# A change to a kernel

A Trainium2 kernel in raw Bass. Each change is traced through the code before it is run; then its result is given, and at the end why.

## The inputs

From the reference program:

~~~python
D_MODEL = 1024
BATCH = 1
SEQ = 512
DEPTH = 1
N_BRANCH = 4
MIX = D_MODEL // 4
ML_HEADS = 4
ML_DH = MIX // ML_HEADS
ML_CHUNK = 64
GLA_HEADS = 4
GLA_DH = MIX // GLA_HEADS
GLA_RANK = 16
GLA_TAU = 16.0
GLA_CHUNK = 16
CONF_WIDTH = 31
SC_WIDTH = 3
FFN_WIDTH = 3
FFN_HIDDEN = ((8 * D_MODEL // 3 + 255) // 256) * 256
EPS = 1e-6
IN_SPLITS = (
    ("ml_q", MIX), ("ml_k", MIX), ("ml_v", MIX), ("ml_o", MIX),
    ("ml_i", ML_HEADS), ("ml_f", ML_HEADS),
    ("gla_q", MIX), ("gla_k", MIX), ("gla_v", MIX), ("gla_r", MIX), ("gla_a", GLA_RANK),
    ("conf", 2 * MIX),
    ("sc", 3 * MIX),
    ("gate", N_BRANCH * D_MODEL),
)
IN_WIDTH = sum(w for _, w in IN_SPLITS)
POOL_WIDTH = D_MODEL // 2
POOL_GROUPS = 4
POOL_GROUP_DIM = POOL_WIDTH // POOL_GROUPS
POOL_WINDOWS = (2, 4, 8, 16)
N_HEADS = 8
HEAD_DIM = 64
ATTN_WIDTH = N_HEADS * HEAD_DIM
ROT_DIM = HEAD_DIM // 4
ROPE_THETA = 500000.0
IDX_HEADS = 8
IDX_DIM = 64
TOPK_MAX = 256
Q_BLOCK = 128
def setup_inputs(seed=0):
    out = dict(first_inputs(seed))
    for name, value in second_inputs(seed + 1).items():
        if name != "x":
            out[name + "_2"] = value
    return out
def setup_inputs(seed=0):
    import zlib
    import numpy as np
    out = dict(_drawn_inputs(seed))
    spreads = {}
    factors = {'tm_post_g': 3.066,
     'cm_post_g': 3.112,
     'ml_i_bias': 64.0,
     'ml_norm_g': 7.443,
     'gla_a_bias': 6.866,
     'gla_norm_g': 6.089,
     'conf_dw_b': 8.0,
     'conf_ln_g': 6.412,
     'conf_ln_b': 34.152,
     'conf_out_b': 25.09,
     'merge_gate_b': 8.0,
     'conv_b_2': 4.422,
     'norm_mix_g_2': 2.955,
     'norm_ffn_g_2': 3.384}
    for name, (base, spread) in spreads.items():
        noise = np.random.default_rng([zlib.crc32(name.encode()), seed]).standard_normal(out[name].shape)
        drawn = base * np.exp(spread * noise) if base else spread * noise
        out[name] = __import__('jax').numpy.asarray(drawn.astype(out[name].dtype))
    for name, factor in factors.items():
        out[name] = (out[name] * factor).astype(out[name].dtype)
    return out
~~~

## The kernel

This version passes the check below. Parts that the changes do not touch are left out, as marked.

~~~python
import numpy as np
import concourse.bass as bass
from concourse import mybir
from contextlib import ExitStack
FP32 = mybir.dt.float32
F32R = mybir.dt.float32r
U32 = mybir.dt.uint32
ALU = mybir.AluOpType
ACT = mybir.ActivationFunctionType
AX = mybir.AxisListType
P = 128
D = 1024
# ... lines 13 to 17 left out
HD = 64
# ... lines 19 to 32 left out
ADA_SUMMED = 6
# ... lines 34 to 54 left out
CONSTS = [("ident", P), ("ones_d", P), ("ones_head", P), ("ones_mix", P), ("causal_st", P), ("causal_qk", P),
# ... lines 56 to 64 left out
def shape_constants():
# ... lines 66 to 72 left out
    put("ones_d", np.full((P, P), 1.0 / D))
# ... lines 74 to 95 left out
        self.bank, self.n, self.full = bank, n, None
# ... lines 97 to 118 left out
def program(nc, A, out):
    ctx = ExitStack()
    with ctx:
# ... lines 122 to 124 left out
        def sem(name):
            if name not in sems:
                sems[name] = ctx.enter_context(nc.semaphore(name))
            return sems[name]
# ... lines 129 to 148 left out
        bank = [ctx.enter_context(nc.psum_tensor(f"bank{b}", [P, 512], FP32)) for b in range(8)]
# ... lines 150 to 158 left out
        def const(name):
            at, n = CONST_AT[name]
            return cst[:, at:at + n]
# ... lines 162 to 164 left out
        ident = const("ident")
# ... lines 166 to 170 left out
        R = 2 * KT * S
# ... lines 172 to 219 left out
        x_sq, x1_sq, y1_rows = area(R, KT, S), area(0, KT, S), area(KT * S, TT, D)
        rows_of = lambda name: y1_rows if name == "wo" else y_rows
# ... lines 222 to 229 left out
        hi_done = sem("w_hi_done")
# ... lines 231 to 255 left out
        U, unit = {}, 0
        for name, n in [("sc", 3), ("conf", 2), ("ifa", 1), ("ml", 4), ("gate3", 4), ("y3", 1), ("gla", 4),
                        ("gate2", 4), ("y2", 1), ("gate0", 4), ("y0", 1), ("gate1", 4), ("y1", 1),
                        ("wo", 4), ("up1", FT), ("down1", FT // 2),
# ... lines 260 to 279 left out
        HALF = S // 2
        OUT_ORDER = [(d, 4 * b + c) for b in range(2) for d in (2, 3) for c in range(4)]
        TURN_BEHIND, MEAN_BEHIND = (2, 5), (3, 5)
        def half_of(b):
            return slice(b * HALF, (b + 1) * HALF)
        tiles, T = Tiles(), {}
# ... lines 286 to 328 left out
        for b in (7, 6, 5, 4, 0, 1, 2, 3):
            take("wo", (b,))
        for b in (7, 6, 5, 4):
            take("res1", (b,))
        take("ss2", HOLD)
        for b in (6, 0, 1, 6):
            take("res1", (b,))
        take("ss2", HOLD)
        for b in (5, 4, 2, 3):
            take("up1", (b,), 1, FT // 2)
# ... lines 339 to 369 left out
        for name, per, step in [(n, 2, 1) for n in ("sc", "conf", "ml", "gla", "gate0", "gate1", "gate2", "gate3", "q", "k",
                                                    "v", "iq", "gp", "ga", "wo2")] + \
                [("up1", 2, 2), ("up2", 2, 2), ("ifa", 1, 1), ("ikw", 1, 1), ("yp", 4, 1), ("ya", 4, 1)] + \
# ... lines 373 to 377 left out
        T["wo"][KT - 1].full = (w_used, U["wo"] + 4, 0)
        for m in range(2):
            T["pool"][2 + m].full = (w_used, U["pool"] + m + 1, 0)
        for k, t in enumerate(T["ss2"] + T["ss4"] + T["ss5"]):
# ... lines 382 to 391 left out
        def _(sp):
# ... lines 393 to 452 left out
            for k in range(4):
                row_unit(U["wo"] + k, A["w_o"][0], k * 2 * P)
            ffn_units("1", A["ffn_w_up"][0], A["ffn_w_down"][0])
            def rows_between(name, X, gather):
                for half in range(2):
                    for hh in range(2):
                        rows = X[hh * HD + half * 8:hh * HD + half * 8 + 8]
                        at = half * HD + hh * 32
                        if name == "ik":
                            if gather:
                                dst, src = turned[name][at:at + 32, :], rows.unsqueeze(1).broadcast_to([8, 4, S])
                            else:
                                dst, src = rows, turned[name][at:at + 32:4, :]
                        else:
                            dst, src = (turned[name][at:at + 32, :], rows) if gather else (rows, turned[name][at:at + 32, :])
                        sp.dma_start(dst, src).then_inc(sem(f"{name}_{'out' if gather else 'back'}"), 16)
            def rotary_out(name, X, last):
                wait_read(sp, last)
# ... lines 471 to 509 left out
        def _(pool):
# ... lines 511 to 523 left out
            def lo(u):
                pool.wait_ge(hi_done, u + 1)
                pool.tensor_tensor(w_lo[u % 2][:, :], raw[u % 2][:, :], w_hi[u % 2][:, :].bitcast(FP32), ALU.subtract)\
                    .then_inc(parted[u % 2], 1)
# ... lines 528 to 535 left out
            for n in range(MT * TT):
# ... lines 537 to 539 left out
                for hh in range(2):
                    h = 2 * t + hh
                    pool.tensor_tensor(tbuf[:, hh, :].rearrange("p (c d) -> p c d", c=CPT),
                                       gl_v[:, j, h * HD:(h + 1) * HD].unsqueeze(1).broadcast_to([P, CPT, HD]),
                                       const("chunk_of").unsqueeze(2).broadcast_to([P, CPT, HD]), ALU.mult)\
                        .then_inc(sem("gl_placed"), 1)
            lo(U["y2"])
            lo(U["wo"] + 2)
# ... lines 548 to 558 left out
            def conv1_done(k, part, i):
                wait_read(pool, T["up1"][2 * k + part], i)
# ... lines 561 to 587 left out
        def _(act):
# ... lines 589 to 786 left out
            log_and_exp()
            gla_squares(1)
            rsqrt(T["gl_ms"][1])
            split(U["y2"] + 1)
            act.wait_ge(w_used, U["y2"] + 1)
            for k in range(2):
                y_split(gl_k[:, k, :], 2 + k, 5 + k)
            def ada_more(b, c):
                for n in ADA_LOADED.get((b, c), ()):
                    if n >= 12:
                        act.wait_ge(sem("ada_turned"), n - 3)
                    ada_load(act, n)
            for b, used in ((0, "y2"), (1, "y0")):
                for c in range(4):
                    gate_step(f"gate{b}", c, b * KT, U[f"gate{b}"] + c, used)
                    ada_more(b, c)
                split(U[f"y{b}"] + 1)
                ada_more(b, 4)
            def merged_hi(n, cs=range(KT)):
                for c in cs:
                    act.wait_ge(sem("added"), KT * n + c + 1)
                    act.activation(h_hi[:, c, :], merged[:, c, :], ACT.Copy).then_inc(sem("h_hi"), 1)
            def summed_square(n, src):
                return act.activation(squared[:, n, :], src, ACT.Square)
            log_and_exp()
            merged_hi(2, range(4))
            y_sums, y_factor = fin_s[:, 0:2 * TT], fin_s[:, 2 * TT:3 * TT]
            def row_square(name, n):
                t = T[name][n]
                wait_full(act, t)
                act.activation(sq[:, n % 2, :], bank[t.bank][:, :], ACT.Square, accum_out=y_sums[:, n:n + 1]).then_inc(sem(f"{name}_sq"), 1)
            def row_factor(name, tt):
                r = y_factor[:, tt:tt + 1]
                act.wait_ge(sem(f"{name}_summed"), tt + 1)
                ch.link(act.activation(r, r, ACT.Ln, scale=1.0 / D, bias=eps))
                act.activation(r, r, ACT.Exp, scale=-0.5).then_inc(sem(f"{name}_rms"), 1)
            def row_scaled(name, tt):
                t = T[name][2 * tt]
                act.wait_ge(sem(f"{name}_rms"), tt + 1)
                release(act.activation(rows_of(name)[:, tt, 0:S], bank[t.bank][:, :], ACT.Copy, scale=y_factor[:, tt:tt + 1]), t)
            def rows(name, tt):
                row_square(name, 2 * tt)
                row_square(name, 2 * tt + 1)
                row_factor(name, tt)
            def x1_square(b, cs):
                for c in cs:
                    act.wait_ge(sem("x_ready"), KT + KT * b + c + 2)
                    act.activation(x1_sq[:, c:c + 2, half_of(b)], x[:, c:c + 2, half_of(b)], ACT.Square).then_inc(sem("x1_sq"), 1)
            def half_rsqrt(b):
                t, tok = T["ss2"][b], half_of(b)
                wait_full(act, t)
                ch.link(act.activation(rstd[:, tok], bank[t.bank][:, 0:HALF], ACT.Ln, bias=eps))
                release(act.activation(rstd[:, tok], rstd[:, tok], ACT.Exp, scale=-0.5), t)
            def ffn_hi(b, cs):
                for c in cs:
                    hn[0] += 1
                    act.wait_ge(sem("h_t"), hn[0])
                    act.activation(h_hi[:, c, half_of(b)], h_t[:, c % 4, :], ACT.Identity, bias=mod[:, 3 * KT + c:3 * KT + c + 1])\
                       .then_inc(sem("h_hi"), 1)
            def ffn_hi_pair(b, c):
                hn[0] += 2
                act.wait_ge(sem("h_t"), hn[0])
                for n in (c, c + 1):
                    kw = dict(scale=gain[:, 2, n:n + 1], bias=mod[:, 3 * KT + n:3 * KT + n + 1])
                    act.activation(h_32[:, n % 4, :], h_t[:, n % 4, :], ACT.Identity, **kw)
                    act.activation(h_hi[:, n, half_of(b)], h_t[:, n % 4, :], ACT.Identity, **kw).then_inc(sem("h_hi"), 1)
            split(U["wo"] + 1)
            merged_hi(2, range(4, KT))
            for k in (1, 2):
                split(U["wo"] + k + 1)
            rows("wo", 0)
            rows("wo", 1)
            row_scaled("wo", 1)
            act.wait_ge(w_used, U["y1"] + 1)
            act.wait_ge(loaded[1], loaded_at(U["up1"] + 1))
# ... lines 862 to 871 stand in the diff
            row_factor("wo", 3)
            ffn_hi(0, (2,))
            row_scaled("wo", 2)
            ffn_hi(0, (3,))
            row_scaled("wo", 3)
            for c in (4, 6):
                ffn_hi_pair(0, c)
# ... lines 879 to 887 stand in the diff
                def part_hi(d, i=0):
                    act.wait_ge(sem("hid" + n), 2 * d + 3 + i * 2)
                    if d >= 2:
                        act.wait_ge(w_used, down + d - 1 + i)
                    k = 2 * (d % 2)
                    act.activation(y_hi[:, k:k + 2, :].rearrange("p a b -> p (a b)"), work[:, bass.ds(i * (2 * S) + d * 2 * S, 2 * S)],
                                   ACT.Copy).then_inc(sem("down_hi" + n), 1)
                def up_units(i, last=False, begun=False):
                    if begun:
                        split(up + 2)
                    for k in range(2):
                        if not begun:
                            split(up + k + 1, i * 2, 2)
                        if last:
                            part_hi(k)
                        act.wait_ge(sem("hid" + n), i * 2 + 1)
                        for part in range(2):
                            t = T["up" + n][2 * k + part]
                            if deferred:
                                wait_read(act, t, i)
                                src = scaled[:, k, part, :]
                            else:
                                wait_full(act, t, i)
                                src = bank[t.bank][:, :]
                            at = COLUMN[taps[2]] + part * FT + k
                            kw = {}
                            if bias:
                                kw["bias"] = par[:, bass.ds(i * 2 + (COLUMN[bias] + part * FT + k), 1)]
                            act.activation(cbuf[:, k, part, :], src, ACT.Identity,
                                           scale=par[:, bass.ds(i * 2 + at, 1)], **kw).then_inc(sem("center" + n), 1)
                        if deferred:
                            act.wait_ge(sem("conv2"), i * 4 + (2 * k + 1))
                        else:
                            wait_read(act, T["up" + n][2 * k], i)
                        act.activation(cbuf[:, k, 0, :], cbuf[:, k, 0, :], ACT.Silu).then_inc(sem("silu" + n), 1)
                up_units(0, begun=True)
                with act.Fori(1, FT // 2 - 1) as i:
                    up_units(i)
                up_units(FT // 2 - 1, last=True)
                split(down + 1)
                split(down + 2)
                part_hi(2)
                with act.Fori(0, 4) as i:
                    for d in (2, 3):
                        split(down + d + 1, i * 2, 2)
                        part_hi(d + 1, i * 2)
                if down + FT // 2 < N_UNITS:
                    split(down + FT // 2)
            ffn("1", ("ffn_dw_w/0", "ffn_dw_w/1", "ffn_dw_w/2"), None)
            log_and_exp()
            def mixed_hi(b, cs):
                for c in cs:
                    act.wait_ge(sem("x_ready"), 3 * KT + KT * b + c + 1)
                    act.activation(h_hi[:, c, half_of(b)], x[:, c, half_of(b)], ACT.Identity, scale=col("norm_mix_g_2", c))\
                       .then_inc(sem("h_hi"), 1)
            def x_square(b, cs):
                for c in cs:
                    act.activation(x_sq[:, c:c + 2, half_of(b)], x[:, c:c + 2, half_of(b)], ACT.Square).then_inc(sem("x_sq"), 1)
            for tt in range(TT - 1):
                rows("down1", tt)
            row_square("down1", 2 * TT - 2)
            mixed_hi(0, (0, 1, 2))
            row_square("down1", 2 * TT - 1)
            mixed_hi(0, (3,))
            row_factor("down1", TT - 1)
            row_scaled("down1", TT - 1)
            mixed_hi(0, (4,))
            split(U["pool"] + 1)
            mixed_hi(0, (5,))
            x_square(0, (0, 2))
            mixed_hi(0, (6, 7))
            x_square(0, (4, 6))
            for c in range(0, KT, 2):
                mixed_hi(1, (c, c + 1))
                x_square(1, (c,))
# ... lines 963 to 1105 left out
        def _(pe):
            def weights_ready(u, i=0):
                pe.wait_ge(parted[u % 2], u // 2 + 1 + i)
            def three(dst, u, at, n, hi, lo, first, last, onto=False):
# ... lines 1110 to 1112 left out
                return pe.matmul(dst, w_lo[s][:, at:at + n], hi, start=False, stop=last, skip_group_check=onto)
            def three_of(dst, w_h, w_l, at, n, hi, lo, first, last, onto=False):
# ... lines 1115 to 1118 left out
                return pe.matmul(dst, w_l, hi, start=False, stop=last, skip_group_check=onto)
            def three_v(dst, u, at, n, hi, lo, first, last, onto=False):
# ... lines 1121 to 1123 left out
                return pe.matmul(dst, hi, w_lo[s][:, at:at + n], start=False, stop=last, skip_group_check=onto)
# ... lines 1125 to 1133 left out
            def column_unit(u, tl, kt=KT, hi=h_hi, lo=h_lo, j=0, rows=P, fresh=False, at=0):
                weights_ready(u, j)
                C = UNIT // kt
                for n, t in enumerate(tl):
                    wait_free(pe, t, j)
                    for k in range(kt):
                        if fresh and n == 0:
                            pe.wait_ge(sem("h_ready"), hseen[0] + k + 1)
                        mm = three(bank[t.bank][0:rows, :], u, k * C + (at + n) * P, rows, hi[:, k, :], lo[:, k, :], k == 0, k == kt - 1)
# ... lines 1143 to 1145 left out
            def fresh_units(u, tl, ks, first):
                for k in ks:
# ... lines 1148 to 1188 left out
            def mean_of_sum(t, parts, there=()):
                wait_free(pe, t)
                for n, src in enumerate(parts):
                    if there:
                        pe.wait_ge(*there[n])
                    mm = pe.matmul(bank[t.bank][:, :], const("ones_d"), src, start=n == 0, stop=n == len(parts) - 1)
# ... lines 1195 to 1234 left out
            done(pe.matmul(bank[t.bank][:, :], const("ones_d"), tbuf[:, 0, :], start=True, stop=True), t)
# ... lines 1236 to 1260 left out
            def conformer_mean(t, src, there):
                wait_free(pe, t)
                for c in range(MT):
                    pe.wait_ge(there, c + 1)
                    mm = pe.matmul(bank[t.bank][:, :], const("ones_mix"), src[:, c, :], start=c == 0, stop=c == MT - 1)
# ... lines 1266 to 1269 left out
            def ml_spread(h):
                t = T["ml_d"][h]
                wait_free(pe, t)
                done(pe.matmul(bank[t.bank][:, :], const("sel")[0:MH, h * P:(h + 1) * P], ml_nm[0:MH, :], start=True, stop=True), t)
# ... lines 1274 to 1339 left out
            def gla_scores(n):
                c, hh = divmod(n, 2)
                rows, t = slice(hh * HD, (hh + 1) * HD), T["gl_a"][n]
                wait_free(pe, t)
                pe.wait_ge(sem("gl_ks"), c + 1)
                for j in range(TT):
                    mm = pe.matmul(bank[t.bank][:, j * P:(j + 1) * P], gl_k[rows, c, j * P:(j + 1) * P],
                                   gl_q[rows, c, j * P:(j + 1) * P], start=True, stop=True)
                done(mm, t)
            def gla_within(n):
                c, hh = divmod(n, 2)
                rows, o = slice(hh * HD, (hh + 1) * HD), T["gl_o"][c]
                wait_read(pe, T["gl_a"][n])
                for j in range(TT):
                    mm = pe.matmul(bank[o.bank][rows, j * P:(j + 1) * P], gl_v[:, j, n * HD:(n + 1) * HD], gl_at[:, j, :],
                                   start=j == 0, stop=False, skip_group_check=True)
                mm.then_inc(sem("gl_at_used"), 1)
            def gla_before(c):
                o = T["gl_o"][c]
                pe.wait_ge(sem("gl_state"), c + 1)
                for k in range(1, NC):
                    for hh in range(2):
                        rows = slice(hh * HD, (hh + 1) * HD)
                        mm = pe.matmul(bank[o.bank][rows, k * GC:(k + 1) * GC], gl_u[rows, :, k - 1], gl_q[rows, c, k * GC:(k + 1) * GC],
                                       start=False, stop=k == NC - 1, skip_group_check=True)
                return mm
            def gla_result(c, tile):
                gla_scores(2 * c)
                gla_scores(2 * c + 1)
                column_part("gate2", tile, 0, 4)
                wait_free(pe, T["gl_o"][c])
                gla_within(2 * c)
                column_part("gate2", tile, 4, KT)
                gla_within(2 * c + 1)
                done(gla_before(c), T["gl_o"][c])
            def gla_mean_square(c):
                wait_read(pe, T["gl_o"][c])
                t = T["gl_ms"][c]
                wait_free(pe, t)
                done(pe.matmul(bank[t.bank][:, :], const("ones_head"), gl_sq, start=True, stop=True), t)
            for c in range(MT):
                wait_read(pe, T["gl_kdT"][c])
            for n in range(TT):
                gla_states(n)
            gla_result(0, 4)
            gla_states(TT)
            gla_mean_square(0)
            for n in range(TT + 1, 2 * TT):
                gla_states(n)
            gla_result(1, 7)
            gla_mean_square(1)
            branch_unit("y2", 2, 4)
            for k in range(2):
                for c in range(4):
                    column_unit(U[f"gate{k}"] + c, T[f"gate{k}"][2 * c:2 * c + 2])
                    for p in ADA_TURNED.get((k, c), ()):
                        ada_columns(T["ada1"][0], p, 8)
                branch_unit(f"y{k}", 2 * k, 6 + 2 * k)
                for p in ADA_TURNED[(k, 4)]:
                    ada_columns(T["ada1"][0], p, 8)
            def out_part(d, c):
                u, t = U["wo"] + d, T["wo"][c]
                tt, half = divmod(c, 2)
                if d == 0:
                    wait_free(pe, t)
                for q in range(2):
                    k = 2 * d + q
                    pe.wait_ge(sem("h_ready"), hseen[0] + k + 1)
                    mm = three_v(bank[t.bank][:, :], u, q * D + half * S, S, h_hi[:, k, tt * P:(tt + 1) * P], h_lo[:, k, tt * P:(tt + 1) * P],
                                 k == 0, k == KT - 1)
                if d == 3:
                    done(mm, t)
                return mm
            def rows_turned(name, res, b, ns=range(4)):
                for i in ns:
                    if i == ns[0]:
                        for n in range(4 * b, 4 * b + 4):
                            wait_read(pe, T[name][n])
                    t = T[res][4 * b + i]
                    wait_free(pe, t)
                    for c in (2 * i, 2 * i + 1):
                        for m in range(2):
                            at = (c % 2) * HALF + m * P
# ... lines 1423 to 1433 stand in the diff
                for c in range(KT):
                    mm = out_part(d, c)
                mm.then_inc(w_used, 1)
            weights_ready(U["wo"] + 2)
            for d, c in OUT_ORDER:
                if (d, c) == (3, 0):
                    weights_ready(U["wo"] + 3)
                mm = out_part(d, c)
                if (d, c) == (2, KT - 1):
                    mm.then_inc(w_used, 1)
                if (d, c) == TURN_BEHIND:
                    rows_turned("wo", "res1", 0)
                if (d, c) == MEAN_BEHIND:
                    half_mean(0)
            hseen[0] += KT
            def ffn(n, behind=None):
                up, down = U["up" + n], U["down" + n]
                def up_part(b, m, ks):
                    weights_ready(up + m)
                    for k in ks:
                        pe.wait_ge(sem("h_ready"), hseen[0] + KT * b + k + 1)
                        for part in range(2):
                            t = T["up1"][2 * m + part]
                            if b == 0 and k == 0:
                                wait_free(pe, t)
                            hi, lo = (y_hi, y_lo) if m else (w_hi[up % 2], w_lo[up % 2])
                            mm = three_of(bank[t.bank][:, half_of(b)], hi, lo, k * 256 + part * P, P, h_hi[:, k, half_of(b)], h_lo[:, k, half_of(b)],
                                          b == 0 and k == 0, b == 1 and k == KT - 1, True)
                            if b == 1 and k == KT - 1:
                                done(mm, t)
                if n == "1":
                    up_part(0, 0, range(4))
                    rows_turned("wo", "res1", 1)
                    up_part(0, 1, range(4))
                    up_part(0, 0, range(4, KT))
                    up_part(0, 1, range(4, 6))
                    half_mean(1)
                    for p in range(20, 24):
                        ada_columns(T["ada2"][0], p, 20)
                    up_part(0, 1, range(6, KT))
                    for m in range(2):
                        up_part(1, m, range(KT))
                    hseen[0] += 2 * KT
                else:
                    fresh_unit(up, T["up2"][0:2])
                    pe.wait_ge(sem("sq_added"), 6)
                    pe.wait_ge(sem("x5_sq"), 8)
                    mean_of_sum(T["ss5"][0], (acc, squared[:, KT - 1, :]))
                    column_unit(up + 1, T["up2"][2:4])
                with pe.Fori(1, FT // 2) as i:
                    for k in range(2):
                        column_unit(up + k, T["up" + n][2 * k:2 * k + 2], j=i)
                def down_unit(d, i=0, first=False, last=False, behind=None):
                    u = down + d
                    weights_ready(u, i)
                    pe.wait_ge(sem("down_lo" + n), d + 1 + i * 2)
                    onto = n == "2"
                    if first and onto:
                        pe.wait_ge(sem("x_ready"), 6 * KT)
                    for c, t in enumerate(T["down" + n]):
                        tt, half = divmod(c, 2)
                        tok = slice(tt * P, (tt + 1) * P)
                        if first:
                            wait_free(pe, t)
                        if first and onto:
                            for m in range(4):
                                pe.matmul(bank[t.bank][:, m * P:(m + 1) * P], x[:, 4 * half + m, tok], ident, start=m == 0, stop=False,
                                          is_transpose=True, skip_group_check=True)
                        for q in range(2):
                            k = 2 * (d % 2) + q
                            mm = three_v(bank[t.bank][:, :], u, q * D + half * S, S, y_hi[:, k, tok], y_lo[:, k, tok],
                                         first and q == 0 and not onto, last and q == 1, onto)
                        if last:
                            done(mm, t)
                        if behind:
                            behind(c)
                    if not last:
# ... lines 1511 to 1516 left out
                down_unit(10, last=True, behind=behind)
# ... lines 1518 to 1521 left out
            def pool_part(b, k, m):
# ... lines 1523 to 1526 left out
                for n in range(2):
                    mm = three(bank[t.bank][:, half_of(n)], u, k * 256 + n * P, P, h_hi[:, k, half_of(b)], h_lo[:, k, half_of(b)],
# ... lines 1529 to 1542 left out
            for ks in (range(4), range(4, KT)):
                for m in range(2):
                    for k in ks:
# ... lines 1546 to 1551 left out
            for tt in range(TT):
                mm = pe.matmul(bank[t.bank][:, tt:tt + 1], x_sq[:, 0, tt * P:(tt + 1) * P], const("ones_d")[:, 0:1], start=True, stop=True)
# ... lines 1554 to 1572 left out
            column_unit(U["ikw"], T["ikw"], rows=P)
# ... lines 1574 to 1667 left out
        def _(dve):
            ch = Chain(dve, "dve_step")
            def lo(u, i=0):
                dve.wait_ge(hi_done, u + 1 + i)
                dve.tensor_tensor(w_lo[u % 2][:, :], raw[u % 2][:, :], w_hi[u % 2][:, :].bitcast(FP32), ALU.subtract)\
                   .then_inc(parted[u % 2], 1)
# ... lines 1674 to 1699 left out
            def ada_sum(n, unit):
# ... lines 1701 to 1703 left out
                last = ADA_SUMMED if n < 4 else KT
                ch.link(dve.tensor_scalar(unit[:, 0, :], unit[:, 0, :], c_act[:, 0:1], None, ALU.mult))
                for k in range(1, last):
                    ins = dve.scalar_tensor_tensor(out=unit[:, 0, :], in0=unit[:, k, :], scalar=c_act[:, k:k + 1], in1=unit[:, 0, :],
                                                   op0=ALU.mult, op1=ALU.add)
                    if k < last - 1:
# ... lines 1710 to 1838 left out
            def ml_mask(h):
# ... lines 1840 to 1843 left out
                dve.tensor_tensor(ml_masked[:, h % 2, :].rearrange("p (j t) -> p j t", j=TT), bank[t.bank][:, :].rearrange("p (j t) -> p j t", j=TT),
                                  const("causal_st").unsqueeze(1).broadcast_to([P, TT, P]), ALU.add).then_inc(sem("ml_masked"), 1)
# ... lines 1846 to 1910 left out
            def gated(name, bias=None, first=False, last=False, low_at=None):
                for c in range(KT):
# ... lines 1913 to 1928 left out
                    if last and c >= 2:
# ... lines 1930 to 1935 left out
            for c in range(MT):
# ... lines 1937 to 1941 left out
                ch.link(dve.tensor_tensor_scan(gl_bs[:, c, :], const("chunk_reset"), gl_bs[:, c, :], 0.0, ALU.mult, ALU.add))
# ... lines 1943 to 1983 left out
            for c in range(MT):
# ... lines 1985 to 1994 left out
                for j in range(TT):
                    wait_read(dve, T["gl_u"][c * TT + j])
                flat = lambda a: a.rearrange("p e k -> p (e k)")
                dve.tensor_tensor_scan(flat(gl_u[:, :, :]), flat(gl_ab[:, :, :]), flat(gl_u[:, :, :]), 0.0, ALU.mult, ALU.add)\
                   .then_inc(sem("gl_state"), 1)
                if c:
                    gla_norm(0)
                for hh in range(2):
                    n = 2 * c + hh
                    if n == 1:
                        lo(U["gate2"] + 3)
                    t = T["gl_a"][n]
                    wait_full(dve, t)
                    if n:
                        dve.wait_ge(sem("gl_at_used"), n)
                    release(dve.copy_predicated(gl_at[:, :, :], const("block_causal").bitcast(U32).unsqueeze(1).broadcast_to([P, TT, P]),
                                                bank[t.bank][:, :].rearrange("p (a b) -> p a b", a=TT)), t)
            gla_norm(1)
            gated("y2", "conf_out_b", low_at=U["gate0"])
            for k in range(2):
                y_lo_of(gl_k[:, k, :], 2 + k, 7 + k)
            def sums(*parts):
                for n in parts:
                    ada_sum(n, ada_place(n))
            lo(U["gate0"] + 1)
            sums(8, 9)
            lo(U["gate0"] + 2)
            sums(10, 11)
            lo(U["gate0"] + 3)
            sums(12, 13)
            lo(U["y0"])
            gated("y0", low_at=U["gate1"])
            lo(U["gate1"] + 1)
            sums(14, 15)
            lo(U["gate1"] + 2)
            sums(16, 17)
            lo(U["gate1"] + 3)
            sums(18, 19)
            lo(U["y1"])
            sums(20, 21)
            ada_out(T["ada1"][0], 2 * KT, 3 * KT)
            wait_read(dve, T["ada1"][0])
            ch.tick(dve.tensor_tensor(gain[:, 1, :], mod[:, 2 * KT:3 * KT], col("tm_post_g", 0, KT), ALU.mult))
            ch.tick(dve.scalar_tensor_tensor(out=gain[:, 2, :], in0=mod[:, 4 * KT:5 * KT], scalar=1.0, in1=col("cm_pre_g", 0, KT),
                                             op0=ALU.add, op1=ALU.mult))
            dve.wait_ge(ch.sem, ch.n)
            gated("y1", last=True, low_at=U["wo"])
            lo(U["wo"] + 1)
            for c in (KT - 2, KT - 1):
                merged_low(c)
            sums(22, 23)
            lo(U["wo"] + 3)
            an = [0]
            def add_square(n):
                if n > 1:
                    dve.wait_ge(sem("sq_added"), an[0])
                dve.tensor_tensor(acc, squared[:, 0, :] if n == 1 else acc, squared[:, n, :], ALU.add).then_inc(sem("sq_added"), 1)
                an[0] += 1
            y_sums, y_factor = fin_s[:, 0:2 * TT], fin_s[:, 2 * TT:3 * TT]
            def row_sum(name, tt):
                dve.wait_ge(sem(f"{name}_sq"), 2 * tt + 2)
                dve.tensor_tensor(y_factor[:, tt:tt + 1], y_sums[:, 2 * tt:2 * tt + 1], y_sums[:, 2 * tt + 1:2 * tt + 2], ALU.add)\
                   .then_inc(sem(f"{name}_summed"), 1)
            def row_scaled(name, tt, halves=(0, 1)):
                dve.wait_ge(sem(f"{name}_rms"), tt + 1)
                for half in halves:
                    t = T[name][2 * tt + half]
                    release(dve.tensor_scalar(rows_of(name)[:, tt, half * S:(half + 1) * S], bank[t.bank][:, :], y_factor[:, tt:tt + 1], None, ALU.mult), t)
            def x_gained(res, k, b, c):
                i, m = divmod(c, 2)
                t = T[res][4 * b + i]
                wait_full(dve, t)
                dve.scalar_tensor_tensor(out=x[:, c, half_of(b)], in0=bank[t.bank][:, m * HALF:(m + 1) * HALF], scalar=gain[:, k, c:c + 1],
                                         in1=x[:, c, half_of(b)], op0=ALU.mult, op1=ALU.add).then_inc(sem("x_ready"), 1)
                if m:
# ... lines 2070 to 2081 stand in the diff
                dve.scalar_tensor_tensor(out=h_t[:, c % 4, :], in0=x[:, c, half_of(b)], scalar=gain[:, 2, c:c + 1], in1=rstd[:, half_of(b)],
                                         op0=ALU.mult, op1=ALU.mult).then_inc(sem("h_t"), 1)
            def ffn_pair(b, c):
                dve.wait_ge(sem("h_ready"), hn[0])
                dve.tensor_tensor(h_t[:, c % 4:c % 4 + 2, :], x[:, c:c + 2, half_of(b)], rstd[:, half_of(b)].unsqueeze(1).broadcast_to([P, 2, HALF]),
                                  ALU.mult).then_inc(sem("h_t"), 2)
            def ffn_pair_lo(b, c):
                hn[0] += 2
                dve.wait_ge(sem("h_hi"), hn[0])
                dve.tensor_tensor(h_lo[:, c:c + 2, half_of(b)], h_32[:, c % 4:c % 4 + 2, :], h_hi[:, c:c + 2, half_of(b)].bitcast(FP32),
                                  ALU.subtract).then_inc(sem("h_ready"), 2)
            def ffn_lo(b, c):
                hn[0] += 1
                dve.wait_ge(sem("h_hi"), hn[0])
                dve.scalar_tensor_tensor(out=h_lo[:, c, half_of(b)], in0=h_t[:, c % 4, :], scalar=mod[:, 3 * KT + c:3 * KT + c + 1],
                                         in1=h_hi[:, c, half_of(b)].bitcast(FP32), op0=ALU.add, op1=ALU.subtract).then_inc(sem("h_ready"), 1)
            for tt in range(2):
                row_sum("wo", tt)
                row_scaled("wo", tt, (0, 1) if tt == 0 else (1,))
# ... lines 2101 to 2108 stand in the diff
            ffn_lo(0, 0)
            row_sum("wo", 3)
            ffn_t(0, 2)
            ffn_lo(0, 1)
            ffn_t(0, 3)
            ffn_lo(0, 2)
            row_scaled("wo", 2, (1,))
            ffn_lo(0, 3)
            row_scaled("wo", 3, (1,))
            for c in (4, 6):
                ffn_pair(0, c)
                for n in range(c - 4, c - 2):
                    x_gained("res1", 1, 1, n)
# ... lines 2122 to 2137 stand in the diff
                deferred = n == "2"
                def part_lo(d, i=0):
                    dve.wait_ge(sem("down_hi" + n), d + 1 + i)
                    k = 2 * (d % 2)
                    flat = lambda a: a[:, k:k + 2, :].rearrange("p a b -> p (a b)")
                    dve.tensor_tensor(flat(y_lo), work[:, bass.ds(i * (2 * S) + d * 2 * S, 2 * S)], flat(y_hi).bitcast(FP32),
                                      ALU.subtract).then_inc(sem("down_lo" + n), 1)
                def up_units(i, last=False, begun=False):
                    if begun:
                        lo(up + 2)
                    for k in range(2):
                        if not begun:
                            lo(up + k + 1, i * 2)
                        if last:
                            part_lo(k)
                        if deferred:
                            for part in range(2):
                                t = T["up2"][2 * k + part]
                                wait_full(dve, t, i)
                                release(dve.tensor_tensor(scaled[:, k, part, :], bank[t.bank][:, :], rstd[:, :], ALU.mult), t)
                        for tap in (1, 0):
                            for part in range(2):
                                t, c = T["up" + n][2 * k + part], cbuf[:, k, part, :]
                                src = scaled[:, k, part, :] if deferred else bank[t.bank][:, :]
                                if tap:
                                    dve.wait_ge(sem("center" + n), i * 4 + (2 * k + part + 1))
                                else:
                                    dve.wait_ge(sem("tap" + n), i * 4 + (2 * k + part + 1))
                                w = par[:, bass.ds(i * 2 + (COLUMN[taps[tap]] + part * FT + k), 1)]
                                back = 2 - tap
                                ins = dve.scalar_tensor_tensor(out=c[:, back:S], in0=src[:, 0:S - back], scalar=w,
                                                               in1=c[:, back:S], op0=ALU.mult, op1=ALU.add)
                                if tap:
                                    ins.then_inc(sem("tap" + n), 1)
                                elif deferred:
                                    ins.then_inc(sem("conv2"), 1)
                                else:
                                    release(ins, t)
                up_units(0, begun=True)
                if n == "1":
                    ada_out(T["ada2"][0], 5 * KT, KT)
                    wait_read(dve, T["ada2"][0])
                    ch.link(dve.tensor_tensor(gain[:, 3, :], mod[:, 5 * KT:6 * KT], col("cm_post_g", 0, KT), ALU.mult))
                with dve.Fori(1, FT // 2 - 1) as i:
                    up_units(i)
                up_units(FT // 2 - 1, last=True)
                lo(down + 1)
                lo(down + 2)
                part_lo(2)
                with dve.Fori(0, 4) as i:
                    for d in (2, 3):
                        lo(down + d + 1, i * 2)
                        part_lo(d + 1, i * 2)
                if down + FT // 2 < N_UNITS:
                    lo(down + FT // 2)
            ffn("1", ("ffn_dw_w/0", "ffn_dw_w/1"))
            def low_part(c, gains, tok=slice(0, S)):
                hn[0] += 1
                dve.wait_ge(sem("h_hi"), hn[0])
                dve.scalar_tensor_tensor(out=h_lo[:, c, tok], in0=x[:, c, tok], scalar=gains[:, c:c + 1], in1=h_hi[:, c, tok].bitcast(FP32),
                                         op0=ALU.mult, op1=ALU.subtract).then_inc(sem("h_ready"), 1)
            def mixed_low(b, c):
                low_part(c, col("norm_mix_g_2", 0, KT), half_of(b))
            for tt in range(TT - 1):
                row_sum("down1", tt)
                row_scaled("down1", tt)
            x_gained("res", 3, 0, 0)
            x_gained("res", 3, 0, 1)
            mixed_low(0, 0)
            x_gained("res", 3, 0, 2)
            mixed_low(0, 1)
            x_gained("res", 3, 0, 3)
            mixed_low(0, 2)
            row_sum("down1", TT - 1)
            mixed_low(0, 3)
# ... lines 2213 to 2234 left out
            for m in range(2):
                for b in range(2):
                    t = T["pool"][2 * b + m]
                    wait_full(dve, t)
                    release(dve.tensor_tensor(pooled[:, 2 * m:2 * m + 2, 16 + b * HALF:16 + (b + 1) * HALF],
                                              bank[t.bank][:, :].rearrange("p (a b) -> p a b", a=2),
                                              rstd[:, half_of(b)].unsqueeze(1).broadcast_to([P, 2, HALF]), ALU.mult), t)
            for t in T["pool"]:
                wait_read(dve, t)
            def window_mean(g):
# ... lines 2245 to 2250 left out
                pc = const("pool_count")[:, g * 16:(g + 1) * 16]
# ... lines 2252 to 2274 left out
            def rotate(name):
                r, sin = turned[name], const("rope_sin")
# ... lines 2277 to 2279 left out
                ch.link(dve.tensor_tensor(r, r, const("rope_cos"), ALU.mult))
                ch.link(dve.tensor_tensor(r, r, turn_part, ALU.add))
                dve.nop().then_inc(sem(f"{name}_turned"), 1)
            def index_sum(p):
# ... lines 2284 to 2296 left out
                if h0 + 2 == NH2:
                    ch.link(dve.tensor_tensor(acc[:, qt * P:N], acc[:, qt * P:N], const("causal_qk"), ALU.add))
# ... lines 2299 to 2309 left out
            ch.link(dve.tensor_copy(masks[0], const("causal_qk")))
# ... lines 2311 to 2488 left out
~~~

## The check

Each version is built for the chip and then run in the instruction-level simulator with its race detector on. The run must end, and the outputs must be finite and agree with the reference within bounds. A version can fail by a data race, a semaphore race, a deadlock, NaN or inf, wrong values, a read of memory that it has not written, or a refusal by the build. The simulator fills memory that was never written with NaN and refuses most reads of bytes that still belong to an earlier tile.

## Change 1, to the kernel above

~~~diff
--- before.py
+++ after.py
@@ -862,10 +862,10 @@
             act.activation(y_hi[:, :, :].rearrange("p a b -> p (a b)"), raw[1][:, :], ACT.Copy).then_inc(sem("ahead_hi"), 1)
             x1_square(0, (0, 2, 4, 6))
             split(U["up1"])
+            rows("wo", 2)
             act.nop().then_inc(hi_done, 1)
-            rows("wo", 2)
+            half_rsqrt(0)
             row_square("wo", 6)
-            half_rsqrt(0)
             ffn_hi(0, (0,))
             row_square("wo", 7)
             ffn_hi(0, (1,))
@@ -879,9 +879,9 @@
                 x1_square(1, (c - 4,))
             x1_square(1, (4, 6))
             half_rsqrt(1)
-            ffn_hi(1, (0, 1))
-            for c in (2, 4, 6):
-                ffn_hi_pair(1, c)
+            for c in (0, 4):
+                ffn_hi(1, (c, c + 1))
+                ffn_hi_pair(1, c + 2)
             def ffn(n, taps, bias):
                 up, down = U["up" + n], U["down" + n]
                 deferred = n == "2"
@@ -1423,11 +1423,13 @@
                             mm = pe.transpose(bank[t.bank][:, at:at + P], rows_of(name)[:, 2 * b + m, c * P:(c + 1) * P], ident)
                     done(mm, t)
             def half_mean(b):
-                t = T["ss2"][b]
+                t, ks = T["ss2"][b], (range(2), (0, 1, 4, 5, 6, 7))[b]
                 pe.wait_ge(sem("x1_sum"), b + 1)
                 wait_free(pe, t)
-                for k in range(2):
-                    mm = pe.matmul(bank[t.bank][:, 0:HALF], const("ones_d"), x1_sq[:, k, half_of(b)], start=k == 0, stop=k == 1)
+                for k in ks:
+                    if k >= 2:
+                        pe.wait_ge(sem("x1_sq"), 4 * b + k // 2 + 1)
+                    mm = pe.matmul(bank[t.bank][:, 0:HALF], const("ones_d"), x1_sq[:, k, half_of(b)], start=k == 0, stop=k == ks[-1])
                 mm.then_inc(sem("ss_done"), 1)
             for d in range(2):
                 weights_ready(U["wo"] + d)
@@ -2070,12 +2072,13 @@
                     dve.wait_ge(sem("x_ready"), k * KT + KT * b + c + 1)
                     dve.nop().then_inc(read[t.bank], 1)
             def x1_sum(b):
-                for k in range(1, 4):
+                last = (3, 1)[b]
+                for k in range(1, last + 1):
                     dve.wait_ge(sem("x1_sq"), 4 * b + k + 1)
                     if k > 1:
-                        dve.wait_ge(sem("x1_added"), 2 * b + k - 1)
+                        dve.wait_ge(sem("x1_added"), k - 1)
                     ins = dve.tensor_tensor(x1_sq[:, 0:2, half_of(b)], x1_sq[:, 0:2, half_of(b)], x1_sq[:, 2 * k:2 * k + 2, half_of(b)], ALU.add)
-                    ins.then_inc(sem("x1_added" if k < 3 else "x1_sum"), 1)
+                    ins.then_inc(sem("x1_added" if k < last else "x1_sum"), 1)
             def ffn_t(b, c):
                 if b or c >= 4:
                     dve.wait_ge(sem("h_ready"), hn[0])
@@ -2101,8 +2104,8 @@
             for c in range(KT):
                 x_gained("res1", 1, 0, c)
             x1_sum(0)
+            lo(U["up1"])
             row_sum("wo", 2)
-            lo(U["up1"])
             wait_read(dve, T["ss2"][0])
             ffn_t(0, 0)
             ffn_t(0, 1)
@@ -2122,16 +2125,20 @@
                 ffn_pair_lo(0, c)
             for c in range(4, KT):
                 x_gained("res1", 1, 1, c)
-            x1_sum(1)
+                if c == 5:
+                    x1_sum(1)
             wait_read(dve, T["ss2"][1])
             ffn_t(1, 0)
             ffn_t(1, 1)
             ffn_lo(1, 0)
             ffn_pair(1, 2)
             ffn_lo(1, 1)
-            for c in (4, 6):
-                ffn_pair(1, c)
-                ffn_pair_lo(1, c - 2)
+            ffn_t(1, 4)
+            ffn_pair_lo(1, 2)
+            ffn_t(1, 5)
+            ffn_lo(1, 4)
+            ffn_pair(1, 6)
+            ffn_lo(1, 5)
             ffn_pair_lo(1, 6)
             def ffn(n, taps):
                 up, down = U["up" + n], U["down" + n]
~~~

### Trace

1. Hunks in order.
- ACT: `rows("wo", 2)` goes ahead of `act.nop().then_inc(hi_done, 1)`, and `half_rsqrt(0)` goes ahead of `row_square("wo", 6)`. Touches `hi_done`, `wo_sq`, `wo_summed`, `rstd`, tile `ss2[0]`.
- ACT, half 1: the order becomes hi 0,1; pair 2,3; hi 4,5; pair 6,7. Touches `h_t`, `h_32`, `h_hi`.
- PE `half_mean`: six columns for b=1, with `x1_sq` waits.
- DVE `x1_sum`: one addition for b=1, and `x1_added` thresholds become `k - 1`.
- DVE: `lo(U["up1"])` goes ahead of `row_sum("wo", 2)`.
- DVE: `x1_sum(1)` goes after c=5, and half 1 alternates `ffn_t` and `ffn_pair`.

2. Can `lo(U["up1"])`, waiting for `hi_done >= up1+1`, be let through by the nop instead of by the split? A nop is a sequencer instruction, and the Trainium skill (PSUM, engine vs sequencer instructions) says such an increment may fire while earlier engine work is in flight. Here the nop follows `rows("wo", 2)`, whose `row_factor` has `act.wait_ge(sem("wo_summed"), 3)`. The third increment comes from DVE `row_sum("wo", 2)`, issued after `lo(U["up1"])`. The nop is therefore unreachable until the `lo` wait has passed, and only the split meets `up1+1`. The moves on the two engines fit together.

3. Does this make a cycle? ACT: split(up1), squares 4 and 5, wait `wo_summed` 3. DVE: x1_sum(0), lo(up1) needing the split, then row_sum needing `wo_sq >= 6`, which squares 4 and 5 supply before ACT's wait. PE fills wo[4] and wo[5] at (3,4) and (3,5), needing neither. `lo(up+2)` waits for `up1+3`: split(up+2) follows the nop, so that count needs both. No cycle is present. The body of `split` is left out.

4. `lo(up1)` no longer waits for `wo_sq >= 6`. Could it overwrite `w_lo` while PE reads it? up1 = wo+4, so its slot is that of wo+2, whose last use is (2,7), where `mm.then_inc(w_used, 1)` sits. The split writes `w_hi` of the same slot, so it must itself be behind that use; its wait is in a left-out line. In `three_v` the visible `w_lo` matmul is the one returned, so the `w_used` increment covers it. The order is inherited through `hi_done`.

5. `half_rsqrt(0)` earlier: it waits for ss2[0], whose matmuls are issued after (3,5) and need `x1_sum >= 1`. DVE issues x1_sum(0) before `lo`. Tiles wo[6] and wo[7] need nothing from ACT here. DVE then runs row_sum 2, waits for the ss2[0] read, and writes ffn_t 0 and 1; `ffn_hi(0,(0,))` gets its `h_t`. `row_sum("wo", 3)` needs eight squares: square 7 stands behind ffn_hi 0 only, which needs ffn_t 0, issued earlier. DVE's `ffn_lo(0, 0)` before that needs only ffn_hi 0. All served.

6. `x1_sum` thresholds. b=0: k=1 waits x1_sq 2 and increments added to 1; k=2 waits x1_sq 3, added 1, increments to 2; k=3 waits x1_sq 4, added 2, increments `x1_sum` to 1. b=1: last=1, k=1 waits `x1_sq >= 6`, adds columns 2:4 into 0:2, and `"x1_added" if k < last` picks `x1_sum`, giving 2. No `x1_added` wait is left at b=1, so the dropped `2 * b` costs nothing.

7. `half_mean`. b=0: ks=0,1, start at 0, stop at 1, no new wait. b=1: ks=0,1,4,5,6,7. Columns 0,1 hold 0+2 and 1+3; the others go in directly, so all eight are counted once, with `ones_d` = 1/D. k=4,5 wait 4+2+1=7; k=6,7 wait 8. ACT posts 5,6,7,8 for pairs 0,2,4,6, so 7 means pair 4 has landed and 8 means pair 6. Start falls only at k=0 and stop at k=7, and every matmul writes `[0:HALF]` of one bank. The operands are those the earlier form already used, at other columns.

8. Can `x1_sum(1)` after c=5 stall? Its sixth `x1_sq` comes from `x1_square(1, (2,))`, needing `x_ready >= 2*KT+4`, met by x_gained 3 in half 1, and standing behind `ffn_hi_pair(0, 6)`, fed by ffn_pair(0,6). Both are earlier on DVE. Pair 4 needs 2*KT+6, met by x_gained 5; pair 6 needs 2*KT+8, met by x_gained 7, which DVE issues afterwards without waiting for PE's mean. The res1 tiles come from `rows_turned("wo", "res1", 1)`, before half_mean(1) on PE.

9. New PE reads of `x1_sq` columns 4..7, half 1: who overwrites them? `x1_sq` is `area(0, KT, S)`, and the hidden values that `part_hi` reads from `work` may lie over it. They are made from up1 tiles, whose last matmuls (b=1, k=KT-1) come after half_mean(1) on in-order PE and need h_ready of half 1. Should `h_32` or `h_t` alias it (placement left out), their half-1 writes come after ss2[1] is full and read, because of `half_rsqrt(1)` and `wait_read(dve, T["ss2"][1])`. The extra reads are inside that fence.

10. Half-1 counts, relative to the base. DVE `h_t`: t0→1, t1→2, pair 2→4, t4→5, t5→6, pair 6→8. ACT waits 1,2,4,5,6,8 in the same column order. `h_hi` rises over 0..7 in order. DVE waits: lo0:1, lo1:2, pair_lo2:4, lo4:5, lo5:6, pair_lo6:8. `h_ready` also rises in column order, as PE's `k + 1` wait needs.

11. Slot reuse. ffn_t(1,4) writes slot 0 after h_ready 2, behind ACT hi0 and DVE lo0. ffn_t(1,5) writes slot 1 after h_ready 4. ffn_pair(1,6) writes slots 2,3 after h_ready 5; pair_lo2 had waited for `h_hi` 4, so both ACT reads of each slot are over. `h_32` slots 2,3 serve pairs 2 and 6 alike: ACT's second write waits for `h_t` 8, which comes from ffn_pair(1,6), itself behind pair_lo2's `h_ready`. ffn_pair(1,2) likewise is behind pair_lo(0,6). lo4 reads slot 0 and lo5 slot 1, untouched by pair 6.

12. Blocking order: lo1 needs hi1 (h_t 2, issued); pair_lo2 needs ACT pair 2 (h_t 4, issued); lo4 needs h_t 5; lo5 needs h_t 6. Each producer is issued before its wait. Arithmetic: columns 4,5 now put `gain[:, 2, c]` in `ffn_t`, and `ffn_hi` adds only `mod`; pairs 2 and 6 apply the gain in ACT. Neither applies it twice nor omits it.

13. Weighing: no fault turned up. The riskiest new access is PE's direct read of `x1_sq` columns 4..7, closed by `pe.wait_ge(sem("x1_sq"), 4 * b + k // 2 + 1)`. Next is the shared `hi_done` count, closed by `row_factor`'s wait for `wo_summed`. The residue is in left-out lines (`split`, Pool, area placement). The forecast is that the check passes.

Verdict before the run: it passes the check (chance of passing: 91 in 100).

### Result

The version passed the check.

## Why change 1 passed

A near version failed with a semaphore race:

~~~text
SemaphoreRace: DVE (I-9406) waits for semaphore $102 w_hi_done >= 39, which can be met by Activation (I-1270) (incremented it to 39) and also by Activation (I-1271) (incremented it to 40): on hardware the wait may pass after either.
~~~

From that version to this one:

~~~diff
--- before.py
+++ after.py
@@ -863,6 +863,6 @@
             x1_square(0, (0, 2, 4, 6))
             split(U["up1"])
+            rows("wo", 2)
             act.nop().then_inc(hi_done, 1)
-            rows("wo", 2)
             half_rsqrt(0)
             row_square("wo", 6)
~~~

The weakest place is DVE `lo(U["up1"])`, which now stands before `row_sum("wo", 2)`. Counting the units gives U["wo"] = 34 and U["up1"] = 38, so it waits for `w_hi_done` >= 39. `split(U["up1"])` raises the count to 39 and `act.nop().then_inc(hi_done, 1)` to 40.

In the near version the nop directly follows the split. The message shows a DVE wait for 39 that Activation's increment to 39 or the next one, to 40, can meet. By the counts above, these are `lo(U["up1"])`, the split and the nop. The PSUM skill page gives the reason: a nop is a sequencer instruction and may increment while earlier engine work is in flight.

Here `rows("wo", 2)` stands between them. Its `row_factor` has `act.wait_ge(sem(f"{name}_summed"), tt + 1)`, that is 3. DVE posts the third increment in `row_sum("wo", 2)`, issued after the `lo` wait, so the nop cannot help to meet that wait. No cycle arises, because DVE needs only the split and then squares 4 and 5, all ahead of ACT's wait.

Before the change the nop was early too, but DVE's `row_sum` stood first: its wait for `wo_sq` >= 6, fed by squares behind the split and the nop, protected `lo`.

The trace in hindsight. Step 2 decided it: it asked whether the nop could meet `hi_done >= up1+1` and closed that with `wo_summed` 3, posted only after the DVE wait. The near version's message confirms that this was a real hazard. Step 3 rightly excluded the cycle that this added dependency could have made. Recounted, the figures in steps 6, 7, 8, 10 and 11 agree with the code.

Step 4 rested on the unprinted wait inside `split`, step 9 on the unprinted placement of `h_32` and `h_t` and on where `work` lies. The pass settles these for the simulator's check; the chip was not run. Step 13 ranked PE's new `x1_sq` reads above the `hi_done` count; no run shown tests the removal of those waits.

To carry over. When a DVE wait moves ahead of another, or a nop that the wait does not count increments the semaphore it waits on, check that the nop's increment is held behind something issued after that wait, or behind the increments that the wait counts, or that an earlier wait of DVE already proves those increments, as `row_sum`'s did before the change, since a sequencer nop does not wait for earlier engine work to complete. Then check that the dependency holding it closes no cycle.
